# A change to a kernel

A Trainium2 kernel in raw Bass. Each change is traced through the code before it is run; then its result is given, and at the end why.

## The inputs

From the reference program:

~~~python
D_MODEL = 1024
BATCH = 1
SEQ = 256
DEPTH = 1
DEC_BATCH = 1
DEC_SEQ = 64
PAST_LEN = 128
CHUNK = 64
LEFT_CHUNKS = 8
ATT_WINDOW = LEFT_CHUNKS * CHUNK
BAND = ATT_WINDOW + CHUNK
N_HEADS = 16
HEAD_DIM = 64
D_ATT = N_HEADS * HEAD_DIM
MAX_REL = 128
N_REL = 2 * MAX_REL + 1
D_CONV = D_MODEL
CONV_WIDTH = 31
N_EXPERTS = 32
TOP_K = 4
D_EXPERT = D_MODEL
SWIGLU_LIMIT = 7.0
SWIGLU_ALPHA = 1.702
MOE_BLOCK = 128
LN_EPS = 1e-5
NEG_INF = -1e30
DN_ALPHA = (2 * DEPTH) ** 0.25
DN_BETA = (8 * DEPTH) ** -0.25
C_IN = 3 * D_ATT + 2 * D_CONV + 2 * D_MODEL
SPLITS = (D_ATT, 2 * D_ATT, 3 * D_ATT, 3 * D_ATT + D_CONV, 3 * D_ATT + 2 * D_CONV,
          3 * D_ATT + 2 * D_CONV + D_MODEL)
kernel_name = 'streaming_band_attn_conformer_conv_moe'
~~~

The reference program's inputs, by name, type and shape:

~~~text
x_prompt: float32 [1, 256, 1024]
x_sample: float32 [1, 64, 1024]
cache_k: float32 [1, 1, 128, 16, 64]
cache_v: float32 [1, 1, 128, 16, 64]
state_conv: float32 [1, 1, 30, 1024]
w_in: float32 [1, 1024, 7168]
b_in: float32 [1, 7168]
rel_bias: float32 [1, 16, 257]
w_att_o: float32 [1, 1024, 1024]
w_dw: float32 [1, 31, 1024]
b_dw: float32 [1, 1024]
conv_ln_g: float32 [1, 1024]
conv_ln_b: float32 [1, 1024]
w_pw: float32 [1, 1024, 1024]
w_out: float32 [1, 1024, 1024]
b_out: float32 [1, 1024]
ln1_g: float32 [1, 1024]
ln1_b: float32 [1, 1024]
w_router: float32 [1, 1024, 32]
b_router: float32 [1, 32]
w_gate: float32 [1, 32, 1024, 1024]
b_gate: float32 [1, 32, 1024]
w_up: float32 [1, 32, 1024, 1024]
b_up: float32 [1, 32, 1024]
w_down: float32 [1, 32, 1024, 1024]
b_down: float32 [1, 32, 1024]
ln2_g: float32 [1, 1024]
ln2_b: float32 [1, 1024]
~~~

## The kernel

This version passes the check below. Parts that the changes do not touch are left out, as marked.

~~~python
from contextlib import ExitStack
import concourse.bass as bass
from concourse import mybir
ALU = mybir.AluOpType
ACT = mybir.ActivationFunctionType
AXX = mybir.AxisListType.X
F32 = mybir.dt.float32
BF16 = mybir.dt.bfloat16
F16 = mybir.dt.float16
I32 = mybir.dt.int32
U32 = mybir.dt.uint32
P = 128
D = 1024
KC = D // P
NP_, NS_ = 256, 64
T = NP_ + NS_
TT = [(0, 128), (128, 128), (256, 64)]
H, HD = 16, 64
PAIRS = H // 2
PAST = 128
KW = 31
HALO = KW - 1
UEXT = 384
US = HALO + NP_ + HALO
CONVN = NP_ + HALO + NS_
E = 32
TOPK = 4
SLOTS = 32
Q = P // SLOTS
MAXB = T // SLOTS
MAXREL = 128
NREL = 2 * MAXREL + 1
REV = 384
ALPHA = 2.0 ** 0.25
EPS = 1e-5
LIMIT = 7.0
SW_ALPHA = 1.702
SCALE = HD ** -0.5
NEG = -1e30
def encoder_step(nc, x_prompt, x_sample, cache_k, cache_v, state_conv, w_in, b_in, rel_bias, w_att_o,
# ... lines 41 to 43 left out
    rev_dram = nc.dram_tensor("rev_bias", [H, REV], F32, kind="Internal").ap()
    def rows(ap):
        return ap[0].rearrange("(c p) n -> p c n", p=P)
    w_in_v = rows(w_in).rearrange("p c (b s n) -> p c b s n", s=2, n=512)
    w_pw_v, w_att_v, w_out_v = (rows(w).rearrange("p c (s n) -> p c s n", s=2) for w in (w_pw, w_att_o, w_out))
    wg_v, wu_v = (w[0].rearrange("e (p c) n -> e p c n", p=P) for w in (w_gate, w_up))
    wd_v = w_down[0].rearrange("e (q p j) n -> e p q (j n)", q=Q, j=2)
# ... lines 51 to 57 left out
    with ctx:
        WB = KC * D
        S0 = 6 * WB
        SB = ctx.enter_context(nc.sbuf_tensor("SB", [P, S0 + 7902], F32))
        PS = ctx.enter_context(nc.psum_tensor("PS", [P, 8, 512], F32))
        def view(off, *dims, rows=P):
            n = 1
            for d in dims:
                n *= d
            ap = SB[0:rows, off:off + n]
            if len(dims) == 2:
                ap = ap.rearrange("p (a b) -> p a b", a=dims[0])
            if len(dims) == 3:
                ap = ap.rearrange("p (a b c) -> p a b c", a=dims[0], b=dims[1])
            return ap
        def view16(off, dt, *dims, rows=P):
            n = 1
            for d in dims:
                n *= d
            ap = SB[0:rows, off:off + (n + 1) // 2].bitcast(dt)
            if len(dims) == 2:
                ap = ap.rearrange("p (a b) -> p a b", a=dims[0])
            if len(dims) == 3:
                ap = ap.rearrange("p (a b c) -> p a b c", a=dims[0], b=dims[1])
            return ap
        wbuf = [view(i * WB, KC, D) for i in range(6)]
        WG, WU, WD = (wbuf[2], wbuf[0]), (wbuf[1], wbuf[5]), (wbuf[4], wbuf[3])
        ring = [view(s * 4096, KC, 512) for s in range(2)]
        qT = view(WB, KC, T)
        kT = view(WB + 5120, KC, T)
# ... lines 88 to 127 left out
        M0 = S0 + 5120
        tin = view(M0, 256)
        xg = view(M0 + 256, 2, Q, SLOTS)
        hT = view(M0 + 512, 2, Q, SLOTS)
        ysb = view(M0 + 768, 256)
        scat = view(M0 + 1024, T)
        bias_hm = view16(M0 + 1344, BF16, 2, 2, 256)
        bias_lo = view16(M0 + 2522, BF16, 2, 256)
# ... lines 136 to 139 left out
        rankT = view16(M0 + 2208, F16, T, rows=E)
# ... lines 141 to 145 left out
        hot = view16(M0 + 2464, BF16, 2)
        hot16 = view16(M0 + 2465, F16, 2, rows=E)
        slotno = view(M0 + 2778, 1)
        slotcol = view(M0 + 2466, MAXB)
# ... lines 150 to 192 left out
        def sem(name):
            if name not in sems:
                sems[name] = ctx.enter_context(nc.semaphore(name))
            return sems[name]
        def apart(eng):
            eng.wait_ge(sem("tables_done"), 1)
        def load_halves(eng, buf, src, name, used=None, count=None):
            step = src.shape[1] // 2
            for h in range(2):
                if used is not None:
                    eng.wait_ge(sem(used[h]), count)
                eng.dma_start(buf[:, 4 * h:4 * h + 4, :], src[:, step * h:step * h + step, :]).then_inc(sem(f"{name}_{h}"), 16)
        def weights(v, e):
            return v[bass.ds(e, 1)].rearrange("a p c n -> p (a c) n")
        def by_chunk(row):
            return row.rearrange("p (q c) -> p q c", c=KC)
        def x_part(tt, half):
            if tt < 2:
                return xs[:, D * tt + 512 * half:D * tt + 512 * half + 512]
            return xs[64 * half:64 * half + 64, 2 * D:2 * D + 512]
        block = ctx.enter_context(nc.Block())
        @block.sync
        def _(sp):
            for tt in range(2):
                sp.dma_start(xtok[:, tt, :], x_prompt[0, P * tt:P * tt + P, :]).then_inc(sem(f"x{tt}_in"), 16)
            sp.dma_start(xtok[0:NS_, 2, :], x_sample[0]).then_inc(sem("x2_in"), 16)
            for s in range(2):
                sp.dma_start(ring[s], w_in_v[:, :, 3, s, :]).then_inc(sem(f"ring{s}"), 16)
            sp.dma_start(ck_tok, ck_v).then_inc(sem("ck_in"), 16)
            sp.dma_start(cv_tok, cv_v).then_inc(sem("cv_in"), 16)
            sp.dma_start(bv_bc, b_in[:, 2 * D:3 * D].broadcast_to([P, D])).then_inc(sem("bv_in"), 16)
            sp.dma_start(bout_bc, b_out.broadcast_to([P, D])).then_inc(sem("bout_in"), 16)
            for k in range(Q):
                r, c = slice(32 * k, 32 * k + 32), slice(256 * k, 256 * k + 256)
                two = slice(512 * (k // 2), 512 * (k // 2) + 512)
                for which, b in enumerate((b_gate, b_up)):
                    sp.dma_start(raw_hm[r, which, :], b[0, :, two]).then_inc(sem("bias_in"), 16)
                    sp.dma_start(raw_lo[r, which, :], b[0, :, c]).then_inc(sem("bias_in"), 16)
                sp.dma_start(ysb[r, :], b_down[0, :, c]).then_inc(sem("bdown_in"), 16)
            def group(s, src, user, count):
                sp.wait_ge(sem(user), count)
                sp.dma_start(ring[s], src).then_inc(sem(f"ring{s}"), 16)
            with sp.Fori(1, 4) as i:
                for s in range(2):
# ... lines 237 to 240 left out
            for s in range(2):
                group(s, w_in_v[:, :, 2, s, :], "proj_mm", 44 + 4 * s)
            sp.dma_start(nks_v[0:PAST - NS_], ck_v[NS_:PAST]).then_inc(sem("kv_out"), 16)
            sp.dma_start(nvs_v[0:PAST - NS_], cv_v[NS_:PAST]).then_inc(sem("kv_out"), 16)
            sp.wait_ge(sem("convout_ready"), 4)
            sp.dma_start(new_conv_p[0, 0], convout[:, 0, :]).then_inc(sem("conv_out"), 16)
            sp.dma_start(new_conv_s[0, 0], convout[:, 1, :]).then_inc(sem("conv_out"), 16)
            def bias_rows(k):
                return bass.AP(tensor=rev_dram.tensor, offset=k * (H // 2) * REV, ap=[[1, P], [REV, H // 2], [1, 2 * P]])
# ... lines 250 to 256 left out
            sp.dma_start(nvp_v, vtok[:, 0:2, :]).then_inc(sem("v_out"), 16)
            sp.dma_start(nvs_v[PAST - NS_:PAST], vtok[0:NS_, 2, :]).then_inc(sem("v_out"), 16)
            for s in range(2):
                group(s, w_att_v[:, :, s, :], "pw_mm", 4 * (s + 1))
            sp.wait_ge(sem("p_mm"), PAIRS)
            load_halves(sp, WG[0], wg_v[0], "wg0")
            sp.wait_ge(sem("o_mm"), PAIRS)
            sp.wait_ge(sem("bias_ready"), 1)
            sp.dma_start(ln1g_bc, ln1_g.broadcast_to([P, D])).then_inc(sem("ln1_in"), 16)
            sp.dma_start(ln1b_bc, ln1_b.broadcast_to([P, D])).then_inc(sem("ln1_in"), 16)
            sp.dma_start(wr, w_router[0].rearrange("(p c) n -> p c n", p=P)).then_inc(sem("wr_in"), 16)
            sp.dma_start(br_bc, b_router.broadcast_to([P, E])).then_inc(sem("wr_in"), 16)
            for s in range(2):
                group(s, w_out_v[:, :, s, :], "ao_mm", 4 * (s + 1))
            sp.wait_ge(sem("ktok_ready"), 6)
            sp.dma_start(nkp_v, ktok[:, 0:2, :]).then_inc(sem("k_out"), 16)
            sp.dma_start(nks_v[PAST - NS_:PAST], ktok[0:NS_, 2, :]).then_inc(sem("k_out"), 16)
            sp.wait_ge(sem("ktok_mm"), 6)
            load_halves(sp, WU[0], wu_v[0], "wu0")
            sp.wait_ge(sem("mix_ready"), KC)
            load_halves(sp, WD[0], wd_v[0], "wd0")
            sp.wait_ge(sem("out_mm"), 3)
            load_halves(sp, WG[1], wg_v[1], "wg1")
            sp.wait_ge(sem("k_out"), 32)
            load_halves(sp, WU[1], wu_v[1], "wu1")
            sp.wait_ge(sem("v_out"), 32)
            sp.wait_ge(sem("logit_mm"), 2)
            load_halves(sp, WD[1], wd_v[1], "wd1")
            sp.wait_ge(sem("tables_done"), 1)
            with sp.Fori(1, E // 2) as q:
                for par in range(2):
                    used = sp.value_load(tbl[0:1, bass.ds(q * 2 + (par - 1), 1)], min_val=1, max_val=200)
                    e = sp.value_load(order[0:1, bass.ds(q * 2 + par, 1)], min_val=0, max_val=E - 1)
                    load_halves(sp, WG[par], weights(wg_v, e), f"wg{par}", ["gate_half", "gate_done"], used)
                    load_halves(sp, WU[par], weights(wu_v, e), f"wu{par}", ["up_half", "up_done"], used)
                    load_halves(sp, WD[par], weights(wd_v, e), f"wd{par}", ["down_half", "down_done"], used)
            used = sp.value_load(tbl[0:1, E - 1:E], min_val=1, max_val=200)
            sp.wait_ge(sem("gate_done"), used)
            sp.dma_start(WG[0][:, 0, :], ln2_g.broadcast_to([P, D])).then_inc(sem("ln2_in"), 16)
            sp.dma_start(WG[0][:, 1, :], ln2_b.broadcast_to([P, D])).then_inc(sem("ln2_in"), 16)
            for tt in range(2):
                sp.wait_ge(sem("y_ready"), tt + 1)
                sp.dma_start(y_prompt[0, P * tt:P * tt + P, :], WG[0][:, 2 + tt, :]).then_inc(sem("y_out"), 16)
            sp.wait_ge(sem("y_ready"), 3)
            sp.dma_start(y_sample[0], WG[0][0:NS_, 4, :]).then_inc(sem("y_out"), 16)
            sp.wait_ge(sem("y_out"), 48)
            sp.wait_ge(sem("kv_out"), 32)
            sp.wait_ge(sem("conv_out"), 32)
        @block.gpsimd
        def _(pool):
            n = [0]
            def link(ins):
                n[0] += 1
                ins.then_inc(sem("pool_chain"), 1)
                pool.wait_ge(sem("pool_chain"), n[0])
# ... lines 312 to 321 left out
            pool.iota(iota, [[1, E]], base=0, channel_multiplier=0,
                      allow_small_or_imprecise_dtypes=True).then_inc(sem("iota_ready"), 1)
            pool.iota(slotbase, [[SLOTS, MAXB]], base=0, channel_multiplier=0,
                      allow_small_or_imprecise_dtypes=True).then_inc(sem("iota_ready"), 1)
            pool.wait_ge(sem("ident_ready"), 1)
            pool.wait_ge(sem("iota_ready"), 2)
# ... lines 328 to 333 left out
            for tt, (_, r) in enumerate(TT):
                link(pool.tensor_scalar(xtok[0:r, tt, :], xtok[0:r, tt, :], ALPHA, None, ALU.mult))
                pool.tensor_tensor(xtok[0:r, tt, :], xtok[0:r, tt, :], bout_bc[0:r], ALU.add).then_inc(sem("xr_ready"), 1)
                pool.wait_ge(sem("xr_ready"), tt + 1)
            pool.wait_ge(sem("bias_in"), 256)
# ... lines 339 to 343 left out
            for part in range(2):
                link(pool.tensor_copy(bias_lo, raw_lo))
                link(pool.tensor_tensor(raw_lo, raw_lo, bias_lo, ALU.subtract))
            pool.tensor_copy(bias_lo, raw_lo).then_inc(sem("bias_ready"), 1)
            pool.wait_ge(sem("bias_ready"), 1)
            link(pool.memset(tri, 1.0))
# ... lines 350 to 377 left out
                    pool.wait_ge(sem("bc_mm"), i + 1)
                    pool.wait_ge(sem("tables_done"), 1)
                    pool.tensor_copy(hot[:, 0:1], onehot[:, bass.ds(e, 1)]).then_inc(sem("hot_ready"), 1)
                    pool.tensor_copy(hot16[:, 0:1], onehot[0:E, bass.ds(e, 1)]).then_inc(sem("hot_ready"), 1)
# ... lines 382 to 386 left out
        def _(act):
# ... lines 388 to 396 left out
            def tile(i, s, t, dst, func, col):
                act.wait_ge(sem("proj_mm"), i * 8 + (s * 4 + t + 1))
                c = s * 4 + t
                act.activation(dst[:, bass.ds(c, 1), :].rearrange("p a n -> p (a n)"), PS[:, t, 0:T], func,
                               bias=parT[:, bass.ds(col + c, 1)]).then_inc(sem("proj_evac"), 1)
# ... lines 402 to 431 left out
            for c in range(KC):
                act.activation(zc[:, c, :], zc[:, c, :], ACT.Silu, bias=parT[:, 72 + c:73 + c],
                               scale=parT[:, 64 + c:65 + c]).then_inc(sem("z_ready"), 1)
            def exps(j):
                pr = probs[j % 2]
                act.wait_ge(sem("scores_ready"), j + 1)
                k = 6 * (j % 2)
                for a, (o, w) in enumerate([(0, 256), (256, 256), (512, 128), (640, 128), (768, 192)]):
                    ins = act.activation(pr[:, o:o + w], pr[:, o:o + w], ACT.Exp, bias=nmax[:, k + a:k + a + 1],
                                         accum_out=psumr[:, k + a:k + a + 1])
                ins.then_inc(sem("exp_done"), 1)
            def evac_p(j):
                pt = pT[j % 2]
                act.wait_ge(sem("p_mm"), j + 1)
                if j == 0:
                    act.wait_ge(sem("conv_out"), 32)
                act.copy(pt[:, 0:512], PS[:, 3, :])
                act.copy(pt[:, 512:896], PS[:, 4, 0:384])
                act.copy(pt[0:64, 896:1024], PS[0:64, 4, 384:512]).then_inc(sem("pT_ready"), 1)
            def evac_o(j):
                act.wait_ge(sem("o_mm"), j + 1)
                act.copy(oT[:, j, :], PS[:, 5, 0:T]).then_inc(sem("o_ready"), 1)
            exps(0)
            for j in range(PAIRS + 1):
# ... lines 456 to 460 left out
            for b in range(6):
                tt, half = b // 2, b % 2
                r = TT[tt][1]
                act.wait_ge(sem("ktok_mm"), b + 1)
                act.copy(ktok[0:r, tt, half * 512:half * 512 + 512], PS[0:r, 4 + b % 4, :]).then_inc(sem("ktok_ready"), 1)
            def std1(tt):
                r = TT[tt][1]
                act.wait_ge(sem("var1"), tt + 1)
                act.activation(rstd[0:r, tt:tt + 1], mv[0:r, tt, 1:2], ACT.Sqrt, bias=eps_c[0:r]).then_inc(sem("std1"), 1)
            def turned_x1(tt):
                act.wait_ge(sem("x1T_mm"), tt + 1)
                act.copy(x1T[:, :, P * tt:P * tt + P], PS[:, 2 * tt:2 * tt + 2, :].rearrange("p b (c n) -> p (b c) n", c=4))\
                   .then_inc(sem("x1T_a"), 1)
            act.wait_ge(sem("xr_ready"), 3)
            act.copy(xtok[64:128, 2, 512:D], xtok[0:64, 2, 512:D]).then_inc(sem("xr2_ready"), 1)
            std1(0)
            act.wait_ge(sem("v_out"), 32)
# ... lines 478 to 485 left out
            act.wait_ge(sem("rankT_mm"), 1)
            act.copy(rankT, PS[0:E, 5, 0:T]).then_inc(sem("rankT_ready"), 1)
            def gathered():
                act.copy(tin, PS[:, 2, 0:256]).then_inc(sem("tin_x"), 1)
            def turned():
                act.copy(xg, PS[:, 3, 256:512].rearrange("p (j q s) -> p j q s", j=2, q=Q)).then_inc(sem("xg_ready"), 1)
            act.wait_ge(sem("gath_mm"), 2)
            gathered()
            act.wait_ge(sem("trx_mm"), 1)
            turned()
            act.wait_ge(sem("tables_done"), 1)
            total = act.value_load(tbl[0:1, E:E + 1], min_val=1, max_val=200)
            with act.Fori(0, total) as i:
                act.wait_ge(sem("gmin"), i + 1)
                act.wait_ge(sem("trx_mm"), i + 1)
                act.activation(tin, PS[:, 0, 0:256], ACT.Sigmoid, scale=SW_ALPHA).then_inc(sem("sig"), 1)
                act.wait_ge(sem("trh_mm"), i + 1)
                act.copy(hT, PS[:, 3, 0:256].rearrange("p (j q s) -> p j q s", j=2, q=Q)).then_inc(sem("hT_ready"), 1)
                act.wait_ge(sem("gath_mm"), i + 3)
                gathered()
                act.wait_ge(sem("trx_mm"), i + 2)
                turned()
                act.wait_ge(sem("down_done"), i + 1)
                act.copy(ysb, PS[:, 2, 256:512]).then_inc(sem("y_sb"), 1)
            for tt, (_, r) in enumerate(TT):
                if tt == 1:
# ... lines 512 to 519 left out
                act.activation(WG[0][0:r, 2 + tt, :], src, ACT.Identity,
                               bias=shift[0:r, tt:tt + 1], scale=rstd[0:r, tt:tt + 1]).then_inc(sem("norm2"), 1)
        @block.vector
        def _(dve):
            n = [0]
            def link(ins):
                n[0] += 1
                ins.then_inc(sem("dve_chain"), 1)
                dve.wait_ge(sem("dve_chain"), n[0])
# ... lines 529 to 544 left out
            for c in range(KC):
                dve.wait_ge(sem("proj_evac"), 4 + 8 + c + 1)
                dve.tensor_tensor(uext[:, c, HALO:HALO + NP_], ua[:, c, 0:NP_], ub[:, c, 0:NP_], ALU.mult).then_inc(sem("u_ready"), 1)
                dve.tensor_tensor(uext[:, c, US:US + NS_], ua[:, c, NP_:T], ub[:, c, NP_:T], ALU.mult).then_inc(sem("u_ready"), 1)
            dve.wait_ge(sem("iota_ready"), 2)
            dve.wait_ge(sem("onehot_ready"), Q)
# ... lines 551 to 556 left out
            for c in range(KC):
                dve.tensor_scalar(yc[:, c, :], uext[:, c, 0:CONVN], dwT[:, c, 0:1], parT[:, 56 + c:57 + c],
                                  ALU.mult, ALU.add).then_inc(sem("conv"), 1)
            with dve.Fori(1, KW) as k:
                for c in range(KC):
# ... lines 562 to 568 left out
            def over_chunks(ap, n):
                return ap.rearrange("p (a n) -> p a n", a=1).broadcast_to([P, KC, n])
# ... lines 571 to 575 left out
            def values(s, tt):
                dve.wait_ge(sem("v_mm"), [(0, 0), (0, 1), (0, 2), (1, 0), (1, 1)].index((s, tt)) + 1)
                for s in range(2) if tt == 2 else [s]:
                    c = slice(512 * s, 512 * s + 512)
                    r = slice(0, P) if tt < 2 else slice(64 * s, 64 * s + 64)
                    dve.tensor_tensor(vtok[0:TT[tt][1], tt, c], PS[r, 2 * s + tt if tt < 2 else 6, :], bv_bc[r, c], ALU.add)\
                       .then_inc(sem("v_ready"), 1)
# ... lines 583 to 592 left out
            def bias_cols(ap, b0, w):
                top = 2 * P - 1 - b0
                return ap[:, :, top:top - w:-1] if top >= w else ap[:, :, top::-1]
# ... lines 596 to 617 left out
            def normalise(j):
                pr = probs[j % 2]
                k = 6 * (j % 2)
                dve.wait_ge(sem("exp_done"), j + 1)
                link(dve.reciprocal(rsum[:, k:k + 5], psumr[:, k:k + 5]))
                for a, (o, n, w) in enumerate([(0, 2, 256), (512, 2, 128), (768, 1, 192)]):
                    v = pr[:, o:o + n * w].rearrange("p (h k) -> p h k", h=n)
                    ins = dve.tensor_tensor(v, v, rsum[:, k + 2 * a:k + 2 * a + n].rearrange("p (h a) -> p h a", a=1)
                                            .broadcast_to([P, n, w]), ALU.mult)
                ins.then_inc(sem("probs_ready"), 1)
# ... lines 628 to 680 left out
            def largest(tiles, bank):
                n = tiles.stop - tiles.start
                link(dve.tensor_tensor(lg[:, tiles, :], PS[:, bank, 0:n * E].rearrange("p (t e) -> p t e", t=n),
                                       br_bc.rearrange("p (a e) -> p a e", a=1).broadcast_to([P, n, E]), ALU.add))
                for tt in range(tiles.start, tiles.stop):
                    ins = dve.max(top8[:, tt, :], lg[:, tt, :])
                link(ins)
                dve.tensor_scalar(ntop[:, tiles], top8[:, tiles, 0], -1.0, None, ALU.mult).then_inc(sem("top_ready"), 1)
# ... lines 689 to 695 left out
                def by_expert(v):
                    return v.rearrange("p (k a) -> p k a", a=1).broadcast_to([P, n * TOPK, E])
# ... lines 698 to 731 left out
            link(dve.tensor_tensor(rank, PS[:, 7, 0:3 * E].rearrange("p (t e) -> p t e", t=3), chosen, ALU.mult))
            dve.tensor_scalar(rank, rank, -1.0, None, ALU.add).then_inc(sem("rank_ready"), 1)
            total_row = PS[0:E, 7, 3 * E:4 * E]
            dve.scalar_tensor_tensor(key, total_row, 64.0, tie, ALU.mult, ALU.subtract)
# ... lines 736 to 740 left out
            link(dve.tensor_reduce(above, key, AXX, ALU.add))
            dve.tensor_scalar(at_place, above_at, above, None, ALU.is_equal).then_inc(sem("at_place_ready"), 1)
            dve.wait_ge(sem("gT_mm"), 1)
            dve.tensor_copy(scat, PS[:, 4, 0:T]).then_inc(sem("scat_ready"), 1)
            dve.wait_ge(sem("order_mm"), 1)
            dve.tensor_copy(order, PS[0:1, 6, E:2 * E])
# ... lines 747 to 768 left out
            link(ins)
            def add_tile(i, tt):
                dve.wait_ge(sem("comb_mm"), i * 3 + (tt + 1))
                if tt < 2:
                    y = yacc[:, D * tt:D * tt + D].rearrange("p (q n) -> p q n", q=Q)
                    ps = PS[:, 4:8, 0:256]
                else:
                    y = yacc[:, 2 * D:2 * D + 512].rearrange("p (b n) -> p b n", b=2)
                    ps = PS[:, 4:6, 0:256]
                dve.scalar_tensor_tensor(y, ps, gcol[:, tt:tt + 1], y, ALU.mult, ALU.add).then_inc(sem("yadd"), 1)
            with dve.Fori(0, E) as k:
                first = dve.value_load(tbl[0:1, bass.ds(k, 1)], min_val=0, max_val=200)
                blocks = dve.value_load(nblk[0:1, bass.ds(k, 1)], min_val=1, max_val=MAXB)
                e = dve.value_load(order[0:1, bass.ds(k, 1)], min_val=0, max_val=E - 1)
                with dve.Fori(0, blocks) as b:
                    i = first + b
                    dve.wait_ge(sem("gate_done"), i + 1)
                    dve.tensor_scalar(PS[:, 0, 0:256], PS[:, 0, 0:256], LIMIT, None, ALU.min).then_inc(sem("gmin"), 1)
                    dve.wait_ge(sem("sig"), i + 1)
                    dve.tensor_tensor(tin, tin, PS[:, 0, 0:256], ALU.mult).then_inc(sem("gsig"), 1)
                    add_tile(i, 0)
                    dve.wait_ge(sem("up_done"), i + 1)
                    dve.tensor_scalar(PS[:, 1, 0:256], PS[:, 1, 0:256], LIMIT, -LIMIT, ALU.min, ALU.max).then_inc(sem("upc"), 1)
                    dve.wait_ge(sem("gsig"), i + 2)
                    dve.wait_ge(sem("upc"), i + 1)
                    dve.scalar_tensor_tensor(tin, PS[:, 1, 0:256], 1.0, tin, ALU.add, ALU.mult).then_inc(sem("h_ready"), 1)
                    add_tile(i, 1)
                    add_tile(i, 2)
                    dve.wait_ge(sem("yadd"), i * 3 + 6)
                    dve.wait_ge(sem("tables_done"), 1)
                    dve.tensor_copy(gcol.rearrange("p (t a) -> p t a", a=1), gates[:, :, bass.ds(e, 1)]).then_inc(sem("gcol_set"), 1)
                    dve.wait_ge(sem("bc_mm"), i + 2)
                    dve.wait_ge(sem("tables_done"), 1)
                    dve.tensor_scalar(scat[:, 0:256], PS[:, 0, 256:512], slotcol[:, bass.ds(b, 1)], None, ALU.is_equal)
                    dve.tensor_scalar(scat[:, 256:T], PS[:, 1, 256:256 + NS_], slotcol[:, bass.ds(b, 1)], None, ALU.is_equal)\
                       .then_inc(sem("scat_ready"), 1)
                    dve.wait_ge(sem("gcol_set"), i + 1)
            total = dve.value_load(tbl[0:1, E:E + 1], min_val=1, max_val=200)
            def var2(tt, src):
                r = TT[tt][1]
                for s in range(2):
                    ins = dve.bn_stats(stats[0:r, tt, 6 * s:6 * s + 6], src[0:r, 512 * s:512 * s + 512])
                link(ins)
                dve.bn_aggr(mv[0:r, tt, :], stats[0:r, tt, :]).then_inc(sem("var2"), 1)
            def shift2(tt):
                r = TT[tt][1]
                dve.wait_ge(sem("var2"), tt + 1)
                dve.wait_ge(sem("std2"), tt + 1)
                link(dve.reciprocal(rstd[0:r, tt:tt + 1], rstd[0:r, tt:tt + 1]))
                dve.scalar_tensor_tensor(shift[0:r, tt:tt + 1], mv[0:r, tt, 0:1], -1.0, rstd[0:r, tt:tt + 1],
                                         ALU.mult, ALU.mult).then_inc(sem("shift2"), 1)
            def affine2(tt):
                r = TT[tt][1]
                v = WG[0][0:r, 2 + tt, :]
                dve.wait_ge(sem("norm2"), tt + 1)
                link(dve.tensor_tensor(v, v, WG[0][0:r, 0, :], ALU.mult))
                dve.tensor_tensor(v, v, WG[0][0:r, 1, :], ALU.add).then_inc(sem("y_ready"), 1)
            add_tile(total, 0)
            dve.wait_ge(sem("yadd"), total * 3 + 4)
# ... lines 828 to 842 left out
        def _(pe):
            def tr(out, in_):
                k = in_.shape[0]
                return pe.transpose(out, in_, ident[0:k, 0:k])
# ... lines 847 to 854 left out
            pe.wait_ge(sem("xT_ready"), 5)
            tr(PS[:, 4, 0:80], par_rows).then_inc(sem("par_mm"), 1)
            pe.wait_ge(sem("xT_ready"), KC)
            def channels(s, wait_bank):
                for t in range(4):
                    wait_bank(t)
                    for c in range(KC):
                        ins = pe.matmul(PS[:, t, 0:T], ring[s][:, c, P * t:P * t + P], xT[:, c, :],
                                        start=(c == 0), stop=(c == KC - 1))
                    ins.then_inc(sem("proj_mm"), 1)
            def proj(i):
                for s in range(2):
                    pe.wait_ge(sem(f"ring{s}"), i * 16 + 16)
                    channels(s, lambda t: pe.wait_ge(sem("proj_evac"), i * 8 + (4 * s + t + 1)))
# ... lines 869 to 897 left out
            def values(s, tt):
                t0, r = TT[tt]
                for c in range(KC):
                    if tt < 2:
                        ins = pe.matmul(PS[:, 2 * s + tt, :], xT[:, c, t0:t0 + r], ring[s][:, c, :],
                                        start=(c == 0), stop=(c == KC - 1))
                    else:
                        for s in range(2):
                            ins = pe.matmul(PS[64 * s:64 * s + 64, 6, :], xT[:, c, t0:t0 + r], ring[s][:, c, :],
                                            start=(c == 0), stop=(c == KC - 1))
                ins.then_inc(sem("v_mm"), 1)
# ... lines 909 to 933 left out
            def pointwise(j, part):
                s, t = j // 4, j % 4
                if part == 0:
                    if t == 0:
                        pe.wait_ge(sem(f"ring{s}"), 16 * 8)
                    if j >= 2:
                        pe.wait_ge(sem("pw_evac"), j - 1)
                for c in range(4 * part, 4 * part + 4):
                    ins = pe.matmul(PS[:, 6 + j % 2, 0:T], ring[s][:, c, P * t:P * t + P], zc[:, c, :],
                                    start=(c == 0), stop=(c == KC - 1))
                if part == 1:
                    ins.then_inc(sem("pw_mm"), 1)
            def transpose_probs(j):
                pr = probs[j % 2]
                pe.wait_ge(sem("probs_ready"), j + 1)
                if j >= 1:
                    pe.wait_ge(sem("pT_ready"), j)
                for h in range(2):
                    for kt in range(2):
                        tr(PS[:, 3, (2 * h + kt) * P:(2 * h + kt) * P + P], pr[:, 256 * h + P * kt:256 * h + P * kt + P])
                    tr(PS[:, 4, P * h:P * h + P], pr[:, 512 + P * h:512 + P * h + P])
                tr(PS[:, 4, 256:384], pr[:, 768:896])
                tr(PS[0:64, 4, 384:512], pr[:, 896:960]).then_inc(sem("p_mm"), 1)
# ... lines 957 to 1022 left out
            def turn_x1(tt):
                r = TT[tt][1]
                pe.wait_ge(sem("x1_ready"), tt + 1)
                for c in range(KC):
                    src = x_part(tt, c // 4)[:, P * (c % 4):P * (c % 4) + P]
                    o = 64 * (c // 4) if tt == 2 else 0
                    out = PS[:, 2 * tt + c // 4, P * (c % 4):P * (c % 4) + P] if tt < 2 else PS[:, 4 + 3 * (c // 4), 64 * (c % 4):64 * (c % 4) + 64]
                    ins = pe.transpose(out, src, ident[o:o + r, o:o + r])
                ins.then_inc(sem("x1T_mm"), 1)
            def logits(tt):
                t0, r = TT[tt]
                for c in range(KC):
                    for o in range(0, P, r):
                        ins = pe.matmul(PS[o:o + r, 5 + tt // 2, E * (tt % 2):E * (tt % 2) + E], x1T[:, c, t0:t0 + r], wr[:, c, :],
                                        start=(c == 0), stop=(c == KC - 1))
                return ins
# ... lines 1039 to 1050 left out
            def ranked(out, tt):
                m = TT[tt][1]
                for s in range(tt + 1):
                    r = TT[s][1]
                    for o in range(0, P, m):
                        w = ones16[0:r, 0:m] if s < tt else tri[0:r, 0:m]
                        ins = pe.matmul(out[o:o + m], w, chosen[0:r, s, :], start=(s == 0), stop=(s == tt))
                return ins
# ... lines 1059 to 1077 left out
            def gather(sel):
                for tt in range(3):
                    for q in range(Q):
                        k = slice(256 * (q % 2), 256 * (q % 2) + 256)
                        r = slice(0, P) if tt < 2 else slice(64 * (q // 2), 64 * (q // 2) + 64)
                        ins = pe.matmul(PS[32 * q:32 * q + 32, 2, 0:256], sel[r, tt, :], x_part(tt, q // 2)[:, k],
                                        start=(tt == 0), stop=(tt == 2))
                ins.then_inc(sem("gath_mm"), 1)
            def turn_x(need):
                pe.wait_ge(sem("tin_x"), need)
                for j in range(2):
                    ins = tr(PS[:, 3, 256 + P * j:256 + P * j + P], tin[:, P * j:P * j + P])
                ins.then_inc(sem("trx_mm"), 1)
            def gate_or_up(bank, buf, loaded, count, which, half, done, hot_count=None):
                for c in range(KC):
                    if c % 4 == 0:
                        pe.wait_ge(sem(f"{loaded}_{c // 4}"), count)
                    if c == 4 and hot_count is not None:
                        pe.wait_ge(sem("hot_ready"), hot_count)
                    for q in range(Q):
                        ins = pe.matmul(PS[32 * q:32 * q + 32, bank, 0:256], xg[:, c % 2, c // 2, :],
                                        buf[:, c, 256 * q:256 * q + 256], start=(c == 0), stop=False)
                    if c == KC // 2 - 1:
                        ins.then_inc(sem(half), 1)
                for q in range(Q):
                    r = slice(64 * (q // 2), 64 * (q // 2) + 64)
                    pe.matmul(PS[32 * q:32 * q + 32, bank, 0:256], hot[r, 0:1].broadcast_to([64, SLOTS]), bias_hm[r, which, q % 2, :],
                              start=False, stop=False)
                for q in range(Q):
                    r = slice(32 * q, 32 * q + 32)
                    ins = pe.matmul(PS[r, bank, 0:256], hot[r, 0:1].broadcast_to([32, SLOTS]), bias_lo[r, which, :],
                                    start=False, stop=True)
                ins.then_inc(sem(done), 1)
            def combine(i, tt):
                pe.wait_ge(sem("yadd"), i * 3 + (3 + tt))
                for q in range(Q):
                    r = slice(32 * q, 32 * q + 32)
                    if tt < 2:
                        out = PS[:, 4 + q, 0:256]
                    else:
                        out = PS[64 * (q // 2):64 * (q // 2) + 64, 4 + q % 2, 0:256]
                    ins = pe.matmul(out, scat[r, TT[tt][0]:sum(TT[tt])], ysb[r, :], start=True, stop=True)
                ins.then_inc(sem("comb_mm"), 1)
# ... lines 1121 to 1127 left out
            with pe.Fori(0, E // 2) as q:
                three = pe.value_load(tbl3[0:1, bass.ds(q, 1)], min_val=0, max_val=200 * 65793)
                starts = [three & 255, (three >> 8) & 255, three >> 16]
                for par in range(2):
                    with pe.Fori(starts[par], starts[par + 1]) as i:
                        pe.wait_ge(sem("xg_ready"), i + 1)
                        pe.wait_ge(sem("gsig"), i + 1)
                        pe.wait_ge(sem("scat_ready"), i + 1)
                        gate_or_up(0, WG[par], f"wg{par}", q * 16 + 16, 0, "gate_half", "gate_done", i * 2 + 2)
                        pe.wait_ge(sem("y_sb"), i + 1)
                        combine(i, 0)
                        pe.wait_ge(sem("h_ready"), i + 1)
                        gate_or_up(1, WU[par], f"wu{par}", q * 16 + 16, 1, "up_half", "up_done")
                        combine(i, 1)
                        pe.wait_ge(sem("sel_ready"), i + 3)
                        pe.wait_ge(sem("tin_x"), i + 1)
                        gather(sel)
                        pe.wait_ge(sem("hT_ready"), i + 1)
                        pe.wait_ge(sem("h_ready"), i + 2)
                        for j in range(2):
                            ins = tr(PS[:, 3, P * j:P * j + P], tin[:, j:256:2])
                        ins.then_inc(sem("trh_mm"), 1)
                        who = hot16[:, 0:1].broadcast_to([E, P])
                        pe.matmul(PS[:, 0, 256:512], who, rankT[:, 0:256], start=True, stop=True)
                        pe.matmul(PS[:, 1, 256:256 + NS_], who, rankT[:, 256:T], start=True, stop=True).then_inc(sem("bc_mm"), 1)
                        combine(i, 2)
                        turn_x(i + 2)
                        pe.wait_ge(sem("hT_ready"), i + 2)
                        for ck in range(KC):
                            if ck % 4 == 0:
                                pe.wait_ge(sem(f"wd{par}_{ck // 4}"), q * 16 + 16)
                            for n in range(Q):
                                ins = pe.matmul(PS[32 * n:32 * n + 32, 2, 256:512], hT[:, ck % 2, ck // 2, :],
                                                WD[par][:, ck, 256 * n:256 * n + 256], start=(ck == 0), stop=(ck == KC - 1))
                            if ck == KC // 2 - 1:
                                ins.then_inc(sem("down_half"), 1)
                        ins.then_inc(sem("down_done"), 1)
            total = pe.value_load(tbl[0:1, E:E + 1], min_val=1, max_val=200)
            pe.wait_ge(sem("y_sb"), total + 1)
            pe.wait_ge(sem("scat_ready"), total + 1)
            for tt in range(3):
                combine(total, tt)
_INS = ["x_prompt", "x_sample", "cache_k", "cache_v", "state_conv", "w_in", "b_in", "rel_bias", "w_att_o",
        "w_dw", "b_dw", "conv_ln_g", "conv_ln_b", "w_pw", "w_out", "b_out", "ln1_g", "ln1_b", "w_router",
        "b_router", "w_gate", "b_gate", "w_up", "b_up", "w_down", "b_down", "ln2_g", "ln2_b"]
_OUTS = [(1, 256, 1024), (1, 64, 1024), (1, 1, 256, 16, 64), (1, 1, 256, 16, 64), (1, 1, 30, 1024),
         (1, 1, 128, 16, 64), (1, 1, 128, 16, 64), (1, 1, 30, 1024)]
def kernel(**inputs):
# ... lines 1176 to 1182 left out
    for name in _INS:
        a = _np.ascontiguousarray(inputs[name])
        arrays[f"in_{name}_dram"] = a
        args.append(nc.dram_tensor(f"in_{name}_dram", a.shape, _mybir.dt.from_np(a.dtype), kind="ExternalInput").ap())
    for i, shape in enumerate(_OUTS):
        args.append(nc.dram_tensor(f"out_{i}_dram", shape, _mybir.dt.float32, kind="ExternalOutput").ap())
# ... lines 1189 to 1192 left out
~~~

## The check

Each version is built for the chip and then run in the instruction-level simulator with its race detector on. The run must end, and the outputs must be finite and agree with the reference within bounds. A version can fail by a data race, a semaphore race, a deadlock, NaN or inf, wrong values, a read of memory that it has not written, or a refusal by the build. The simulator fills memory that was never written with NaN and refuses most reads of bytes that still belong to an earlier tile.

## Change 1, to the kernel above

~~~diff
--- before.py
+++ after.py
@@ -81,7 +81,9 @@
                 ap = ap.rearrange("p (a b c) -> p a b c", a=dims[0], b=dims[1])
             return ap
         wbuf = [view(i * WB, KC, D) for i in range(6)]
-        WG, WU, WD = (wbuf[2], wbuf[0]), (wbuf[1], wbuf[5]), (wbuf[4], wbuf[3])
+        WG, WU, WD = (wbuf[1], wbuf[0]), (wbuf[2], wbuf[3]), (wbuf[4], wbuf[5])
+        every = SB[:, 0:6 * WB].rearrange("p (m c n) -> p m c n", m=6, c=KC)
+        WGU = every[:, 1:3], every[:, 0:4:3]
         ring = [view(s * 4096, KC, 512) for s in range(2)]
         qT = view(WB, KC, T)
         kT = view(WB + 5120, KC, T)
@@ -129,6 +131,7 @@
         tin = view(M0, 256)
         xg = view(M0 + 256, 2, Q, SLOTS)
         hT = view(M0 + 512, 2, Q, SLOTS)
+        sg = view(M0 + 512, 256)
         ysb = view(M0 + 768, 256)
         scat = view(M0 + 1024, T)
         bias_hm = view16(M0 + 1344, BF16, 2, 2, 256)
@@ -196,12 +199,9 @@
             return sems[name]
         def apart(eng):
             eng.wait_ge(sem("tables_done"), 1)
-        def load_halves(eng, buf, src, name, used=None, count=None):
+        def load_half(eng, h, buf, src, name):
             step = src.shape[1] // 2
-            for h in range(2):
-                if used is not None:
-                    eng.wait_ge(sem(used[h]), count)
-                eng.dma_start(buf[:, 4 * h:4 * h + 4, :], src[:, step * h:step * h + step, :]).then_inc(sem(f"{name}_{h}"), 16)
+            eng.dma_start(buf[:, 4 * h:4 * h + 4, :], src[:, step * h:step * h + step, :]).then_inc(sem(f"{name}_{h}"), 16)
         def weights(v, e):
             return v[bass.ds(e, 1)].rearrange("a p c n -> p (a c) n")
         def by_chunk(row):
@@ -259,7 +259,8 @@
             for s in range(2):
                 group(s, w_att_v[:, :, s, :], "pw_mm", 4 * (s + 1))
             sp.wait_ge(sem("p_mm"), PAIRS)
-            load_halves(sp, WG[0], wg_v[0], "wg0")
+            for h in range(2):
+                load_half(sp, h, WU[0], wu_v[0], "wu0")
             sp.wait_ge(sem("o_mm"), PAIRS)
             sp.wait_ge(sem("bias_ready"), 1)
             sp.dma_start(ln1g_bc, ln1_g.broadcast_to([P, D])).then_inc(sem("ln1_in"), 16)
@@ -272,26 +273,35 @@
             sp.dma_start(nkp_v, ktok[:, 0:2, :]).then_inc(sem("k_out"), 16)
             sp.dma_start(nks_v[PAST - NS_:PAST], ktok[0:NS_, 2, :]).then_inc(sem("k_out"), 16)
             sp.wait_ge(sem("ktok_mm"), 6)
-            load_halves(sp, WU[0], wu_v[0], "wu0")
+            for h in range(2):
+                load_half(sp, h, WG[0], wg_v[0], "wg0")
             sp.wait_ge(sem("mix_ready"), KC)
-            load_halves(sp, WD[0], wd_v[0], "wd0")
+            for h in range(2):
+                load_half(sp, h, WD[0], wd_v[0], "wd0")
             sp.wait_ge(sem("out_mm"), 3)
-            load_halves(sp, WG[1], wg_v[1], "wg1")
+            for h in range(2):
+                load_half(sp, h, WG[1], wg_v[1], "wg1")
             sp.wait_ge(sem("k_out"), 32)
-            load_halves(sp, WU[1], wu_v[1], "wu1")
+            for h in range(2):
+                load_half(sp, h, WD[1], wd_v[1], "wd1")
             sp.wait_ge(sem("v_out"), 32)
             sp.wait_ge(sem("logit_mm"), 2)
-            load_halves(sp, WD[1], wd_v[1], "wd1")
+            for h in range(2):
+                load_half(sp, h, WU[1], wu_v[1], "wu1")
             sp.wait_ge(sem("tables_done"), 1)
             with sp.Fori(1, E // 2) as q:
                 for par in range(2):
                     used = sp.value_load(tbl[0:1, bass.ds(q * 2 + (par - 1), 1)], min_val=1, max_val=200)
                     e = sp.value_load(order[0:1, bass.ds(q * 2 + par, 1)], min_val=0, max_val=E - 1)
-                    load_halves(sp, WG[par], weights(wg_v, e), f"wg{par}", ["gate_half", "gate_done"], used)
-                    load_halves(sp, WU[par], weights(wu_v, e), f"wu{par}", ["up_half", "up_done"], used)
-                    load_halves(sp, WD[par], weights(wd_v, e), f"wd{par}", ["down_half", "down_done"], used)
+                    for h, read in enumerate(("gu_half", "gu_read")):
+                        sp.wait_ge(sem(read), used)
+                        load_half(sp, h, WG[par], weights(wg_v, e), f"wg{par}")
+                        load_half(sp, h, WU[par], weights(wu_v, e), f"wu{par}")
+                    for h, read in enumerate(("down_half", "down_done")):
+                        sp.wait_ge(sem(read), used)
+                        load_half(sp, h, WD[par], weights(wd_v, e), f"wd{par}")
             used = sp.value_load(tbl[0:1, E - 1:E], min_val=1, max_val=200)
-            sp.wait_ge(sem("gate_done"), used)
+            sp.wait_ge(sem("gu_read"), used)
             sp.dma_start(WG[0][:, 0, :], ln2_g.broadcast_to([P, D])).then_inc(sem("ln2_in"), 16)
             sp.dma_start(WG[0][:, 1, :], ln2_b.broadcast_to([P, D])).then_inc(sem("ln2_in"), 16)
             for tt in range(2):
@@ -497,10 +507,8 @@
             total = act.value_load(tbl[0:1, E:E + 1], min_val=1, max_val=200)
             with act.Fori(0, total) as i:
                 act.wait_ge(sem("gmin"), i + 1)
-                act.wait_ge(sem("trx_mm"), i + 1)
-                act.activation(tin, PS[:, 0, 0:256], ACT.Sigmoid, scale=SW_ALPHA).then_inc(sem("sig"), 1)
+                act.activation(sg, tin, ACT.Sigmoid, scale=SW_ALPHA).then_inc(sem("sig"), 1)
                 act.wait_ge(sem("trh_mm"), i + 1)
-                act.copy(hT, PS[:, 3, 0:256].rearrange("p (j q s) -> p j q s", j=2, q=Q)).then_inc(sem("hT_ready"), 1)
                 act.wait_ge(sem("gath_mm"), i + 3)
                 gathered()
                 act.wait_ge(sem("trx_mm"), i + 2)
@@ -782,26 +790,25 @@
                 e = dve.value_load(order[0:1, bass.ds(k, 1)], min_val=0, max_val=E - 1)
                 with dve.Fori(0, blocks) as b:
                     i = first + b
-                    dve.wait_ge(sem("gate_done"), i + 1)
-                    dve.tensor_scalar(PS[:, 0, 0:256], PS[:, 0, 0:256], LIMIT, None, ALU.min).then_inc(sem("gmin"), 1)
+                    add_tile(i, 0)
+                    add_tile(i, 1)
+                    dve.wait_ge(sem("gu_done"), i + 1)
+                    dve.tensor_scalar(tin, PS[:, 0, 0:256], LIMIT, None, ALU.min).then_inc(sem("gmin"), 1)
+                    dve.tensor_scalar(PS[:, 0, 256:512], PS[:, 0, 256:512], LIMIT, -LIMIT, ALU.min, ALU.max).then_inc(sem("upc"), 1)
                     dve.wait_ge(sem("sig"), i + 1)
-                    dve.tensor_tensor(tin, tin, PS[:, 0, 0:256], ALU.mult).then_inc(sem("gsig"), 1)
-                    add_tile(i, 0)
-                    dve.wait_ge(sem("up_done"), i + 1)
-                    dve.tensor_scalar(PS[:, 1, 0:256], PS[:, 1, 0:256], LIMIT, -LIMIT, ALU.min, ALU.max).then_inc(sem("upc"), 1)
-                    dve.wait_ge(sem("gsig"), i + 2)
+                    dve.tensor_tensor(tin, tin, sg, ALU.mult).then_inc(sem("gsig"), 1)
                     dve.wait_ge(sem("upc"), i + 1)
-                    dve.scalar_tensor_tensor(tin, PS[:, 1, 0:256], 1.0, tin, ALU.add, ALU.mult).then_inc(sem("h_ready"), 1)
-                    add_tile(i, 1)
+                    dve.wait_ge(sem("gsig"), i + 1)
+                    dve.scalar_tensor_tensor(tin, PS[:, 0, 256:512], 1.0, tin, ALU.add, ALU.mult).then_inc(sem("h_ready"), 1)
+                    dve.wait_ge(sem("trh_mm"), i + 1)
+                    dve.tensor_copy(hT, PS[:, 3, 0:256].rearrange("p (j q s) -> p j q s", j=2, q=Q)).then_inc(sem("hT_ready"), 1)
                     add_tile(i, 2)
                     dve.wait_ge(sem("yadd"), i * 3 + 6)
                     dve.wait_ge(sem("tables_done"), 1)
                     dve.tensor_copy(gcol.rearrange("p (t a) -> p t a", a=1), gates[:, :, bass.ds(e, 1)]).then_inc(sem("gcol_set"), 1)
                     dve.wait_ge(sem("bc_mm"), i + 2)
                     dve.wait_ge(sem("tables_done"), 1)
-                    dve.tensor_scalar(scat[:, 0:256], PS[:, 0, 256:512], slotcol[:, bass.ds(b, 1)], None, ALU.is_equal)
-                    dve.tensor_scalar(scat[:, 256:T], PS[:, 1, 256:256 + NS_], slotcol[:, bass.ds(b, 1)], None, ALU.is_equal)\
-                       .then_inc(sem("scat_ready"), 1)
+                    dve.tensor_scalar(scat, PS[:, 1, 0:T], slotcol[:, bass.ds(b, 1)], None, ALU.is_equal).then_inc(sem("scat_ready"), 1)
                     dve.wait_ge(sem("gcol_set"), i + 1)
             total = dve.value_load(tbl[0:1, E:E + 1], min_val=1, max_val=200)
             def var2(tt, src):
@@ -1088,26 +1095,21 @@
                 for j in range(2):
                     ins = tr(PS[:, 3, 256 + P * j:256 + P * j + P], tin[:, P * j:P * j + P])
                 ins.then_inc(sem("trx_mm"), 1)
-            def gate_or_up(bank, buf, loaded, count, which, half, done, hot_count=None):
-                for c in range(KC):
-                    if c % 4 == 0:
-                        pe.wait_ge(sem(f"{loaded}_{c // 4}"), count)
-                    if c == 4 and hot_count is not None:
-                        pe.wait_ge(sem("hot_ready"), hot_count)
-                    for q in range(Q):
-                        ins = pe.matmul(PS[32 * q:32 * q + 32, bank, 0:256], xg[:, c % 2, c // 2, :],
-                                        buf[:, c, 256 * q:256 * q + 256], start=(c == 0), stop=False)
-                    if c == KC // 2 - 1:
-                        ins.then_inc(sem(half), 1)
+            def gate_up(par, c):
+                for q in range(Q):
+                    ins = pe.matmul(PS[32 * q:32 * q + 32, 0, :].rearrange("p (w n) -> p w n", w=2), xg[:, c % 2, c // 2, :],
+                                    WGU[par][:, :, c, 256 * q:256 * q + 256], start=(c == 0), stop=False)
+                return ins
+            def gate_up_bias():
                 for q in range(Q):
                     r = slice(64 * (q // 2), 64 * (q // 2) + 64)
-                    pe.matmul(PS[32 * q:32 * q + 32, bank, 0:256], hot[r, 0:1].broadcast_to([64, SLOTS]), bias_hm[r, which, q % 2, :],
-                              start=False, stop=False)
+                    pe.matmul(PS[32 * q:32 * q + 32, 0, :].rearrange("p (w n) -> p w n", w=2), hot[r, 0:1].broadcast_to([64, SLOTS]),
+                              bias_hm[r, :, q % 2, :], start=False, stop=False)
                 for q in range(Q):
                     r = slice(32 * q, 32 * q + 32)
-                    ins = pe.matmul(PS[r, bank, 0:256], hot[r, 0:1].broadcast_to([32, SLOTS]), bias_lo[r, which, :],
-                                    start=False, stop=True)
-                ins.then_inc(sem(done), 1)
+                    ins = pe.matmul(PS[r, 0, :].rearrange("p (w n) -> p w n", w=2), hot[r, 0:1].broadcast_to([32, SLOTS]),
+                                    bias_lo[r], start=False, stop=True)
+                ins.then_inc(sem("gu_done"), 1)
             def combine(i, tt):
                 pe.wait_ge(sem("yadd"), i * 3 + (3 + tt))
                 for q in range(Q):
@@ -1131,25 +1133,31 @@
                 for par in range(2):
                     with pe.Fori(starts[par], starts[par + 1]) as i:
                         pe.wait_ge(sem("xg_ready"), i + 1)
-                        pe.wait_ge(sem("gsig"), i + 1)
-                        pe.wait_ge(sem("scat_ready"), i + 1)
-                        gate_or_up(0, WG[par], f"wg{par}", q * 16 + 16, 0, "gate_half", "gate_done", i * 2 + 2)
-                        pe.wait_ge(sem("y_sb"), i + 1)
-                        combine(i, 0)
-                        pe.wait_ge(sem("h_ready"), i + 1)
-                        gate_or_up(1, WU[par], f"wu{par}", q * 16 + 16, 1, "up_half", "up_done")
-                        combine(i, 1)
+                        for c in range(KC):
+                            if c % 4 == 0:
+                                pe.wait_ge(sem(f"wg{par}_{c // 4}"), q * 16 + 16)
+                                pe.wait_ge(sem(f"wu{par}_{c // 4}"), q * 16 + 16)
+                            ins = gate_up(par, c)
+                            if c == 0:
+                                pe.wait_ge(sem("y_sb"), i + 1)
+                                pe.wait_ge(sem("scat_ready"), i + 1)
+                                combine(i, 0)
+                            if c == 3:
+                                ins.then_inc(sem("gu_half"), 1)
+                                combine(i, 1)
+                            if c == KC - 1:
+                                ins.then_inc(sem("gu_read"), 1)
+                        pe.wait_ge(sem("hot_ready"), i * 2 + 2)
+                        gate_up_bias()
                         pe.wait_ge(sem("sel_ready"), i + 3)
                         pe.wait_ge(sem("tin_x"), i + 1)
                         gather(sel)
-                        pe.wait_ge(sem("hT_ready"), i + 1)
+                        who = hot16[:, 0:1].broadcast_to([E, P])
+                        pe.matmul(PS[:, 1, 0:T], who, rankT, start=True, stop=True).then_inc(sem("bc_mm"), 1)
                         pe.wait_ge(sem("h_ready"), i + 2)
                         for j in range(2):
                             ins = tr(PS[:, 3, P * j:P * j + P], tin[:, j:256:2])
                         ins.then_inc(sem("trh_mm"), 1)
-                        who = hot16[:, 0:1].broadcast_to([E, P])
-                        pe.matmul(PS[:, 0, 256:512], who, rankT[:, 0:256], start=True, stop=True)
-                        pe.matmul(PS[:, 1, 256:256 + NS_], who, rankT[:, 256:T], start=True, stop=True).then_inc(sem("bc_mm"), 1)
                         combine(i, 2)
                         turn_x(i + 2)
                         pe.wait_ge(sem("hT_ready"), i + 2)
~~~

### Trace

1. The hunks in order:
 - Buffers: `WG` = wbuf 1, 0; `WU` = 2, 3; `WD` = 4, 5; new `every` and `WGU`.
 - New `sg` at M0+512, 256 words, on the words of `hT`.
 - `load_halves` becomes `load_half`, with the waits moved to the callers.
 - The SP first loads are renamed and reordered; the SP loop waits on `gu_half`, `gu_read`, `down_half`, `down_done`; the ln2 loads wait on `gu_read`.
 - ACT: the sigmoid reads `tin` and writes `sg`; its `trx_mm` wait and the `hT` copy go.
 - DVE: gate and up both come from bank 0, the min goes into `tin`, the `gsig` wait falls from i+2 to i+1, the `hT` copy arrives, and `scat` comes from bank 1 in one instruction.
 - PE: `gate_up` and `gate_up_bias` write 512 columns of bank 0; the loop is reordered; waits on `gsig`, on `h_ready` i+1 and on `hT_ready` i+1 go; `bc` goes to bank 1, columns 0:320.

2. Do the weight views agree with the loads? `every[:, 1:3]` is buffers 1, 2, which are `WG[0]`, `WU[0]`. `every[:, 0:4:3]` is buffers 0, 3, which are `WG[1]`, `WU[1]`. Gate lands in columns 0:256 and up in 256:512, the order of `which` in `bias_hm` and `bias_lo`. Each matmul has 2×256 = 512 fp32 outputs, one 2 KiB bank, the limit in the Trainium skill's PSUM page.

3. Initial loads. Physical buffer 2 is still filled after `p_mm`, 1 after `ktok_mm`, 4 after `mix_ready`, 0 after `out_mm`, 5 after `k_out`, 3 after `logit_mm`. Only the names moved, each with its own semaphore name, so nothing is filled earlier than before.

4. Reloads. At q=1, par=0, `used` is table entry 1, the blocks finished after expert 0. `gu_half` is incremented at c=3 and `gu_read` at c=7, once per block, on the matmul itself; matmuls complete in order. A half of both gate and up is thus released after its last read. The ln2 loads into buffer 1 wait for entry 31 (31 experts finished), so the last even expert has read it.

5. Does `sg` overwrite `hT` still being read? For block i=5, ACT writes `sg` after its trip 4 passed `act.wait_ge(sem("down_done"), i + 1)`, that is 5. Those down matmuls are the last readers of the previous `hT`. At i=0 there is no earlier `hT` in the loop. Closed by that wait.

6. Who holds `tin` when DVE writes the min? `gu_done` i+1 follows `xg_ready` i+1, which ACT raises after `trx_mm` i+1, the last PE read of the gathered `tin`. The sigmoid reads it after `gmin` i+1. Both crossings are ordered.

7. What does `gsig` hold at the changed wait? In the old kernel PE ran `pe.wait_ge(sem("gsig"), i + 1)` before the gate of block 0, whereas the loop's increment came after `gate_done`. DVE then waited for `gsig` i+2 after one increment per block. A passing old run therefore needs one increment before the loop, in unprinted lines. The diff has no hunk there, so that increment remains.

8. Run the new code with that start. At i=0 `gsig` is 1 before `dve.tensor_tensor(tin, tin, sg, ALU.mult)` finishes. `dve.wait_ge(sem("gsig"), i + 1)` asks for 1 and passes at once. At i=7 the count is 8 before the multiply ends and the wait asks for 8. On the last trip it is likewise one short. The wait never waits for its own multiply.

9. Does something else order the multiply with `scalar_tensor_tensor(tin, PS[:, 0, 256:512], 1.0, tin, ...)`? `upc` i+1 is raised by an instruction in front of the multiply, so it says nothing about the multiply's end. The two instructions are adjacent on DVE, the second reading and overwriting the `tin` that the first writes. The Trainium skill's VectorE page states that the drain does not make a same-engine read-after-write safe. This pair is unordered in every block.

10. Bank 0 reuse: does PE restart `gate_up` for block i+1 while DVE still reads bank 0? PE passed `h_ready` i+2 in block i. By the same argument as step 7, `h_ready` starts with one increment, since the old PE waited i+1 before the first up matmuls. So i+2 means the final multiply of block i is done, after which DVE does not touch bank 0. Closed.

11. Bank 1: `bc` is written after `scat_ready` i+1, waited on at c=0, and DVE reads it after `bc_mm` i+2. One increment of `bc_mm` comes before the loop, as the i+2 count implies. `scat` itself is rewritten only after `add_tile(i, 2)` saw `comb_mm` i*3+3, so PE has read it.

12. Bank 3: the `hT` copy used to stand on ACT ahead of `gathered()`. Now DVE copies `PS[:, 3, 0:256]` after `trh_mm` i+1. ACT, released by the same `trh_mm`, runs `gathered()` and raises `tin_x` i+2. PE runs `combine(i, 2)`, which waits only for `yadd` 3i+5, tile 1 of the same block and earlier on DVE, and then `turn_x(i + 2)`, which waits only for `tin_x`. It writes `PS[:, 3, 256:512]`.

13. Does a wait put the DVE copy before that write? PE's `hT_ready` i+2 comes after `turn_x`, and the removed ACT order no longer helps. At i=0 PE may write bank 3 while DVE reads it. ACT's `turned()` read of bank 3 is equally unordered with the DVE copy. The PSUM page makes any such pair on one bank and quadrant a collision, even with disjoint columns. A second unordered pair.

14. Weighing. No cycle shows: each block's waits are met by the previous block or by earlier instructions. The `tin` read-after-write of steps 8 and 9 has no ordering in the first block already, whatever the schedule; the bank 3 overlap of steps 12 and 13 follows later in the same block. Both are accesses that nothing orders. The forecast is a data race, first on `tin` between the two DVE multiplies.

Verdict before the run: it fails with a data race (chance of passing: 4 in 100).

### Result

The version failed with a data race.

~~~text
RaceCondition: Single-core race (core 0)
READ(SB) without proper synchronization with prior op WRITE(SB) which is DVE instruction #508, but this READ is only synchronized with DVE instructions through #507.
Prior Instruction I-1910 : DVE TensorTensor wait:S[sig]>=R[DVE_tmp_1904] out=[dt.float32@SB_set+54272:[[57054, 128], [1, 256]]] in=[dt.float32@SB_set+54272:[[57054, 128], [1, 256]], dt.float32@SB_set+54784:[[57054, 128], [1, 256]]] op=AluOpType.mult  update:S[gsig]++1
Current Instruction I-1913 : DVE TensorScalarPtr wait:S[gsig]>=R[DVE_tmp_1904] out=[dt.float32@SB_set+54272:[[57054, 128], [1, 256]]] in=[dt.float32@PS_set+256:[[4096, 128], [1, 256]], 1, dt.float32@SB_set+54272:[[57054, 128], [1, 256]]] op0=AluOpType.add reverse0=False op1=AluOpType.mult reverse1=False apply_transpose=False is_tensor_scalar_addr=False is_scalar_tensor_tensor=True is_tensor_tensor_scan=False negate_second_output=False  update:S[h_ready]++1
~~~

## Trying a fix

Steps 8 and 9 found this fault: I-1910, the multiply that raises `gsig`, and I-1913, which reads the same `tin` but is ordered only through DVE #507, not #508. The wait needs `i + 2`. Steps 12 and 13's bank 3 pair also needs `hT_ready` before `turn_x`.

~~~diff
--- before.py
+++ after.py
@@ -799,5 +799,5 @@
                     dve.tensor_tensor(tin, tin, sg, ALU.mult).then_inc(sem("gsig"), 1)
                     dve.wait_ge(sem("upc"), i + 1)
-                    dve.wait_ge(sem("gsig"), i + 1)
+                    dve.wait_ge(sem("gsig"), i + 2)
                     dve.scalar_tensor_tensor(tin, PS[:, 0, 256:512], 1.0, tin, ALU.add, ALU.mult).then_inc(sem("h_ready"), 1)
                     dve.wait_ge(sem("trh_mm"), i + 1)
@@ -1160,6 +1160,6 @@
                         ins.then_inc(sem("trh_mm"), 1)
                         combine(i, 2)
+                        pe.wait_ge(sem("hT_ready"), i + 2)
                         turn_x(i + 2)
-                        pe.wait_ge(sem("hT_ready"), i + 2)
                         for ck in range(KC):
                             if ck % 4 == 0:
~~~

With one `gsig` increment before the loop, `i + 2` counts this block's multiply. The moved `hT_ready` wait puts the DVE copy before PE's write and ACT's read of bank 3. No cycle arises: the copy needs `trh_mm`, raised earlier, and nothing from `turn_x`. The remaining risk is in left-out lines: PE's dropped `gsig` wait may also have protected a first use of bank 0. A pass is more likely than not. Chance of passing: 80 in 100.

The patched version passed the check.

The pass confirms that the wait at `i + 2` ends the `tin` race and that the moved wait causes no deadlock; the version was not run on a chip. Both hunks supply missing order, so the patch cures the fault and keeps the rewrite. It gives up the overlap of the `hT` copy with `turn_x`. No run tested the bank 3 hunk alone. The increments of `gsig` and `hT_ready` before the loop stand in left-out lines and were inferred from the printed waits of the passing kernel.

## Why change 1 failed

A wait orders two instructions only if its count cannot be reached without the increment of the first, or of something ordered after the first. The passing kernel had `i + 2`, which counts the one before the loop, the `i` of the earlier blocks and this block's multiply.

Bank 3 was protected by ACT's queue: it issued the `hT` copy ahead of `gathered()`, whose `tin_x` released `turn_x`.

A chip is exposed too: by the Trainium skill's VectorE page, adjacent DVE instructions without a semaphore can read stale data. How many columns would be stale here is not run.

The trace in hindsight. The forecast of a data race on `tin` was right. Steps 7 to 9 decided it and hold. Step 7 infers the increment before the loop, which stands in left-out lines, from the printed waits; the message and the pass with `i + 2` agree with it.

Steps 12 and 13 hold by the printed waits, but the first run stopped at `tin` and the patched version closes both pairs, so whether the check would refuse the bank 3 overlap by itself is not run.

Step 14's absence of a deadlock is borne out for the patched version only.

To carry over. When a rewrite changes the number in a semaphore wait, count the increments made before the loop as well, and check that the wait cannot be met until the instruction it guards against, or one ordered after it, has incremented, also between neighbours on VectorE. When a copy moves to another engine, look for what its old queue order kept apart in the same PSUM bank.
